# A change to a kernel

A Trainium2 kernel in Tile. Each change is traced through the code before it is run; then its result is given, and at the end why.

## The inputs

From the reference program:

~~~python
D_MODEL = 1024
BATCH = 1
SEQ = 512
DEPTH = 2
GRID_W = 64
CTX_LEN = 256
N_EVEN = (DEPTH + 1) // 2
N_ODD = DEPTH // 2
S5_WIDTH = D_MODEL // 2
S5_GROUP = 16
S5_GROUPS = S5_WIDTH // S5_GROUP
S5_STATE = 64
NA_WIDTH = D_MODEL - S5_WIDTH
NA_HEAD_DIM = 64
NA_HEADS = NA_WIDTH // NA_HEAD_DIM
NA_WIN_R = 8
NA_WIN_C = 16
IN_WIDTH = S5_WIDTH + 3 * NA_WIDTH
MIX_WIDTH = S5_WIDTH + NA_WIDTH
D_FF = 4 * D_MODEL
N_MOD = 6
EPS = 1e-6
NEG_INF = -1e30
kernel_name = 'hybrid_s5_natten_fnet_dit_trunk'
_drawn_inputs = setup_inputs
def setup_inputs(seed: int = 0) -> dict:
    key = jax.random.key(seed)
    ks = jax.random.split(key, 24)
    f32 = jnp.float32
    def nrm(k, shape, std):
        return jax.random.normal(k, shape, f32) * std
    G, P, H = S5_GROUPS, S5_STATE, S5_GROUP
    x = nrm(ks[0], (BATCH, SEQ, D_MODEL), 1.0)
    c = nrm(ks[1], (BATCH, D_MODEL), 1.0)
    ctx = nrm(ks[2], (BATCH, CTX_LEN, D_MODEL), 1.0)
    c_ctx = nrm(ks[3], (D_MODEL,), 1.0)
    w_mod = nrm(ks[4], (DEPTH, D_MODEL, N_MOD * D_MODEL), 0.5 * D_MODEL ** -0.5)
    b_mod = nrm(ks[5], (DEPTH, N_MOD * D_MODEL), 0.02)
    norm_g = 1.0 + nrm(ks[6], (DEPTH, 4, D_MODEL), 0.05)
    w_in = nrm(ks[7], (N_EVEN, D_MODEL, IN_WIDTH), D_MODEL ** -0.5)
    w_out_even = nrm(ks[8], (N_EVEN, MIX_WIDTH, D_MODEL), MIX_WIDTH ** -0.5)
    s5_lam_re = -0.5 + nrm(ks[9], (N_EVEN, 2, G, P), 0.01)
    s5_lam_im = math.pi * jnp.arange(P, dtype=f32) + nrm(ks[10], (N_EVEN, 2, G, P), 0.01)
    s5_log_dt = jax.random.uniform(ks[11], (N_EVEN, 2, G), f32, minval=math.log(1e-3), maxval=math.log(1e-1))
    s5_b_re = nrm(ks[12], (N_EVEN, 2, G, P, H), (2.0 * H) ** -0.5)
    s5_b_im = nrm(ks[13], (N_EVEN, 2, G, P, H), (2.0 * H) ** -0.5)
    s5_c_re = nrm(ks[14], (N_EVEN, 2, G, H, P), (2.0 * P) ** -0.5)
    s5_c_im = nrm(ks[15], (N_EVEN, 2, G, H, P), (2.0 * P) ** -0.5)
    s5_d = nrm(ks[16], (N_EVEN, S5_WIDTH), 1.0)
    s5_w_glu = nrm(ks[17], (N_EVEN, S5_WIDTH, S5_WIDTH), S5_WIDTH ** -0.5)
    na_rpb = nrm(ks[18], (N_EVEN, NA_HEADS, 2 * NA_WIN_R - 1, 2 * NA_WIN_C - 1), 0.1)
    w_fourier = nrm(ks[19], (N_ODD, D_MODEL, D_MODEL), D_MODEL ** -0.5)
    w_ff1 = nrm(ks[20], (DEPTH, D_MODEL, D_FF), D_MODEL ** -0.5)
    w_ff2 = nrm(ks[21], (DEPTH, D_FF, D_MODEL), D_FF ** -0.5)
    return {'x': x, 'c': c, 'ctx': ctx, 'c_ctx': c_ctx, 'w_mod': w_mod, 'b_mod': b_mod, 'norm_g': norm_g,
            'w_in': w_in, 'w_out_even': w_out_even, 's5_lam_re': s5_lam_re, 's5_lam_im': s5_lam_im,
            's5_log_dt': s5_log_dt, 's5_b_re': s5_b_re, 's5_b_im': s5_b_im, 's5_c_re': s5_c_re,
            's5_c_im': s5_c_im, 's5_d': s5_d, 's5_w_glu': s5_w_glu, 'na_rpb': na_rpb,
            'w_fourier': w_fourier, 'w_ff1': w_ff1, 'w_ff2': w_ff2}
def setup_inputs(seed=0):
    import zlib
    import numpy as np
    out = dict(_drawn_inputs(seed))
    spreads = {}
    factors = {'s5_lam_re': 8.0,
     's5_b_re': 3.148,
     's5_b_im': 3.249,
     's5_c_re': 3.163,
     's5_c_im': 3.212,
     'na_rpb': 8.0}
    for name, (base, spread) in spreads.items():
        noise = np.random.default_rng([zlib.crc32(name.encode()), seed]).standard_normal(out[name].shape)
        drawn = base * np.exp(spread * noise) if base else spread * noise
        out[name] = __import__('jax').numpy.asarray(drawn.astype(out[name].dtype))
    for name, factor in factors.items():
        out[name] = (out[name] * factor).astype(out[name].dtype)
    return out
~~~

## The kernel

This version passes the check below. Parts that the changes do not touch are left out, as marked.

~~~python
import math
from contextlib import ExitStack
import concourse.bass as bass
import concourse.tile as tile
from concourse import mybir
F32 = mybir.dt.float32
F32R = mybir.dt.float32r
U32 = mybir.dt.uint32
I32 = mybir.dt.int32
AF = mybir.ActivationFunctionType
ALU = mybir.AluOpType
AX = mybir.AxisListType
PSUM = bass.MemoryType.PSUM
DRAM = bass.MemoryType.DRAM
D = 1024
S = 512
# ... lines 17 to 19 left out
MULT, ADD, SUB, MAX, MIN = ALU.mult, ALU.add, ALU.subtract, ALU.max, ALU.min
# ... lines 21 to 24 left out
LN2B = math.log(2.0) - LN2A
TP1 = 6.28125
TP2 = 0.0019350051879882812
TP3 = 2.0 * math.pi - TP1 - TP2
class Weights:
# ... lines 30 to 33 left out
    def _tile(self, dt, tag, n0, n1):
        n = self.n[tag]
        self.n[tag] += 1
        pool = self.pools[tag][n % len(self.pools[tag])]
        t = pool.tile([128, self.SIZE], dt, tag=tag, name=f"{tag}{n}", bufs=self.pools[tag].count(pool))
        return t[:, 0:n0 * n1].rearrange("p (a b) -> p a b", a=n0)
    def raw(self, src, n0, n1):
        t = self._tile(F32, "wraw", n0, n1)
        if src is not None:
            self.nc.sync.dma_start(t, src)
# ... lines 44 to 56 stand in the diff
            self.nc.gpsimd.dma_start(t, src)
        return parts
def interleave(*gens):
    live = list(gens)
    while live:
        for g in list(live):
            for _ in range(g[1]):
# ... lines 64 to 68 left out
def chain(*gens):
    for g in gens:
        yield from g
def trunk(tc, I, out, dump=None):
    nc = tc.nc
    V, A, P, T, SY = nc.vector, nc.scalar, nc.gpsimd, nc.tensor, nc.sync
    es = ExitStack()
    def pool(name, bufs=1, side=None, space=None):
        if space is DRAM:
            return tc.tile_pool(name=name, bufs=bufs, space=space)
        kw = {} if space is None else {"space": space}
        return tc.tile_pool(name=name, bufs=bufs, side=side, reuse_waits="tile", **kw)
    def mm3(ps, lh, ll, rh, rl, start, stop):
        T.matmul(ps, lh, rh, start=start, stop=False)
        T.matmul(ps, lh, rl, start=False, stop=False)
        T.matmul(ps, ll, rh, start=False, stop=stop)
    with es:
        cst = es.enter_context(pool("cst"))
        sml = es.enter_context(pool("sml", bufs=4))
        drp = es.enter_context(pool("drp", space=DRAM))
        wp = es.enter_context(pool("wp", side="right"))
        bigp = es.enter_context(pool("bigp", side="right"))
        ps = es.enter_context(pool("ps", space=PSUM))
        W = Weights(nc, [wp, wp], [wp, wp])
        def ps_mm(nm="mm"):
# ... lines 94 to 101 stand in the diff
        SY.dma_start(K0, I["cst"])
        cT = K0[:, 0:16].rearrange("p (k c) -> p k c", c=2)
        bm1, bm0, ng = K0[:, 16:24], K0[:, 24:32], K0[:, 32:40]
        lam, ldt, sel = K0[:, 40:168].rearrange("p (c n) -> p c n", c=2), K0[:, 168:232], K0[0:4, 232:234]
        ident = cst.tile([128, 128], F32, name="ident")
# ... lines 107 to 112 stand in the diff
        P.memset(quart, 1 << 30)
        nidx = s5.tile([128, 98], I32, name="nidx")
        cs = cst.tile([128, 8, 2], F32, name="cs")
        csr = s5.tile([128, 8, 4], F32R, name="csr")
        A.activation(cs, cT, AF.Tanh, scale=0.5)
        V.tensor_scalar(cs, cs, 0.5, 0.5, MULT, ADD)
        V.tensor_tensor(cs, cs, cT, MULT)
        A.copy(csr[:, :, 0:2], cs)
        V.tensor_tensor(csr[:, :, 2:4], cs, csr[:, :, 0:2].bitcast(F32), SUB)
        def rstd(src, junk):
            ss = sml.tile([128, 1], F32, tag="ss", name="ss")
            A.activation(junk, src, AF.Square, accum_out=ss)
            ms = sml.tile([128, 1], F32, tag="ms", name="ms")
            P.tensor_scalar(ms, ss, 1.0 / D, EPS, MULT, ADD)
            r = sml.tile([128, 1], F32, tag="rstd", name="rstd")
            P.tensor_tensor(r, ms, mhalf, ALU.pow)
            return r
# ... lines 130 to 157 stand in the diff
        ch, cl = cc[:, 0], cc[:, 1]
        XY = s5.tile([128, 2, 64, 9], F32, name="XY")
        FK = s5.tile([128, 2, 64, 8], F32, name="FK")
        Fi = s5.tile([128, 32], I32, name="Fi")
        lam8 = s5.tile([128, 32], F32, name="lam8")
        dT = s5.tile([16, 32], F32, name="dT")
        def win(i):
            return W.pair(I["w_in"][0, :, i * 256:(i + 1) * 256].rearrange("(k p) n -> p k n", p=128), 8, 256)
        def proj(dst, wh, wl, xh, xl):
            for k in range(8):
                mm3(dst, wh[:, k], wl[:, k], xh[:, k], xl[:, k], k == 0, k == 7)
        stx = ExitStack()
        st1 = stx.enter_context(pool("st1"))
        wmp = stx.enter_context(pool("wmp", bufs=2))
        zp = stx.enter_context(pool("zp", bufs=2))
        def load_mod(k):
            wm = wmp.tile([128, 8, 2, 128], F32, tag="wm", name="wm")
            for s_, slot in enumerate((1, 0)):
                SY.dma_start(wm[:, :, s_], I["w_mod"][0, :, slot * D + k * 128: slot * D + (k + 1) * 128]
# ... lines 177 to 180 left out
        for t in range(6):
            src = I["xP"][t * 128:(t + 1) * 128] if t < 4 else I["ctx"][(t - 4) * 128:(t - 3) * 128]
            x_ = st1.tile([128, D], F32, name=f"xt{t}")
            (A if t % 2 else SY).dma_start(x_, src)
            xt.append(x_)
        wms[1] = load_mod(1)
        def cmul(dre, dim_, src, bre, bim, t1, t2):
            V.tensor_tensor(t1, src, bre, MULT)
            V.tensor_tensor(t2, src, bim, MULT)
            V.tensor_tensor(dre, t1[:, 0], t2[:, 1], SUB)
            V.tensor_tensor(dim_, t1[:, 1], t2[:, 0], ADD)
        with pool("s5t", side="right") as st:
# ... lines 193 to 219 left out
            nn, r, ab, sn, co = (small(n) for n in ("nn", "r", "ab", "sn", "co"))
# ... lines 221 to 277 left out
        Ac = s5.tile([128, 8, 2], F32, name="Ac")
        Bc = s5.tile([128, 8, 2], F32, name="Bc")
# ... lines 280 to 285 left out
        def mod_cols(k):
# ... lines 287 to 294 left out
            pg = ps_mm("gp")
# ... lines 296 to 313 left out
        for s_ in range(10):
# ... lines 315 to 318 left out
            if s_ >= 2:
                k = s_ - 2
                for mt in range(4):
                    wh, wl = wu[mt // 2]
                    cw = slice((mt % 2) * 128, (mt % 2) * 128 + 128)
# ... lines 324 to 334 left out
        for mt in range(4):
# ... lines 336 to 340 left out
            cw = slice((mt % 2) * 128, (mt % 2) * 128 + 128)
# ... lines 342 to 344 left out
        def qkv_gen():
            for grp in (4, 5, 6, 7, 2, 3):
                wh, wl = win(grp)
                kind = ("q", "k", "v")[grp // 2 - 1]
                half = grp % 2
                if kind in "qk":
                    for m in range(2):
                        mt = half * 2 + m
                        cw = slice(m * 128, m * 128 + 128)
# ... lines 354 to 365 left out
                else:
                    co = slice(half * 256, half * 256 + 256)
                    for t in range(4):
                        tk = slice(t * 128, (t + 1) * 128)
# ... lines 370 to 374 left out
                    for t in range(2):
                        tk = slice(t * 128, (t + 1) * 128)
# ... lines 377 to 443 left out
        def s5_scan(b):
# ... lines 445 to 472 left out
            def scan(z, dec):
                zf, df = z.rearrange("p c g n -> p c (g n)"), dec.rearrange("p g n -> p (g n)")
# ... lines 475 to 488 left out
            for d in range(2):
                rows = slice(d * 64, d * 64 + 64)
                cw = slice(2 * d, 2 * d + 64)
# ... lines 492 to 501 left out
            c0 = (b % 2) * 64
            A.copy(y8[:, :, c0:c0 + 64].rearrange("p t (g h) -> p t g h", g=4), py.rearrange("p g t h -> p t g h"))
            yield
            if b % 2:
                yt = ps_mm("yt").rearrange("p (t n) -> p t n", t=8)
                for t in range(8):
                    T.transpose(yt[:, t], y8[:, t], ident[0:64, 0:64])
                A.copy(gh[:, b // 2].rearrange("p (c r t) -> p t r c", c=8, r=8),
                       yt.rearrange("p t (r c) -> p t r c", r=8))
                yield
        def s5_gen():
            for b in range(8):
                yield from s5_scan(b)
                if b + 2 < 8:
                    yield from s5_params(b + 2)
        for b in range(2):
            for _ in s5_params(b):
                pass
        wd = drp.tile([8, 5, 8, 15, 8], F32, name="wd")
        for i in range(8):
            SY.dma_start(wd[i].rearrange("a h r c -> a (h r) c"),
                         bass.AP(I["rpb"].tensor, 7 - i, [[8, 5], [47, 120], [1, 8]]))
        interleave((s5_gen(), 1), (qkv_gen(), 1))
        sx.close()
        if dump:
            dump("y", gh)
            dump("qT", qT)
            dump("kT", kT)
        wp2 = es.enter_context(pool("wp2", side="right"))
        W.pools["whi"] = W.pools["wlo"] = [wp, wp, wp2]
# ... lines 532 to 538 stand in the diff
        ml = mixp.tile([128, 8, S], F32R, name="ml")
        nab = mx.enter_context(pool("nab"))
        RM = big("acc", F32, "RM")
        Rb = RM[:, 0:2048].rearrange("p (a h f) -> p a h f", a=4, h=8)
        for b in range(2):
            for r in range(8):
                p0 = b * 64 + r * 8
                SY.dma_start(Rb[p0:p0 + 8].rearrange("p a h f -> p (a h) f"),
                             wd[:, 1 - b:5 - b, :, 7 - r:15 - r].rearrange("i a h r c -> i (a h) (r c)"))
        msk = RM[:, 2048:2816].rearrange("p (v a f) -> p v a f", v=3, a=4)
        SY.dma_start(msk, I["mask"])
        Rv = Rb.rearrange("p a h f -> p h a f")
        N0, N1 = big("fh", F32, "N0"), big("fl", F32, "N1")
        bias = []
        for v, a0, na, bt in ((0, 1, 3, N0[:, 2048:3584]), (1, 0, 4, N0[:, 0:2048]), (2, 0, 3, N1[:, 0:1536])):
            bt = bt.rearrange("p (h n) -> p h n", h=8)
            P.tensor_tensor(bt.rearrange("p h (a f) -> p h a f", a=na), Rv[:, :, a0:a0 + na],
                            msk[:, v, None, a0:a0 + na].to_broadcast([128, 8, na, 64]), ADD)
            bias.append(bt)
# ... lines 558 to 560 left out
        def na_gen():
            cts = []
            for ct in range(4):
                if ct == 0:
                    slabs = [(0, 64, vl[0:64, 0]), (64, 128, vl[:, 1])]
                elif ct == 3:
# ... lines 567 to 569 left out
                bt = bias[0 if ct == 0 else 2 if ct == 3 else 1]
# ... lines 571 to 573 left out
            def scores(i):
                ct, h = divmod(i, 8)
                bt, nl, k0, _ = cts[ct]
# ... lines 577 to 585 left out
                nm = sml.tile([128, 1], F32, tag="nm", name="nm")
# ... lines 587 to 609 left out
            for i in range(38):
# ... lines 611 to 618 left out
                yield
        def glu_gen():
            gHL = big("acc", F32R, "gHL").rearrange("p (c k n) -> p c k n", c=2, k=4)
            gH, gL = gHL[:, 0], gHL[:, 1]
            for k in range(4):
                e1 = nab.tile([128, 512], F32, tag="e1", name="e1")
                e2 = ps_mm("e2")
# ... lines 626 to 629 left out
                A.activation(e2, e1, AF.Tanh, scale=math.sqrt(2.0 / math.pi))
                V.scalar_tensor_tensor(y, e2, 1.0, y, ADD, MULT)
                A.activation(y, y, AF.Copy, scale=0.25)
                split_to(gH[:, k], gL[:, k], y)
                yield
            wh, wl = W.pair(I["w_glu"].rearrange("(k p) n -> p k n", p=128), 4, 512)
            yield
            for m in range(4):
                pz = ps_mm("pz")
                for k in range(4):
                    mm3(pz, wh[:, k, m * 128:m * 128 + 128], wl[:, k, m * 128:m * 128 + 128], gH[:, k], gL[:, k],
                        k == 0, k == 3)
                tz = nab.tile([128, 512], F32, tag="e1", name="tz")
                A.activation(tz, pz, AF.Tanh)
# ... lines 644 to 659 stand in the diff
        mx.close()
        if dump:
            dump("mh", mh)
            dump("ml", ml)
        hp = es.enter_context(pool("hp"))
# ... lines 665 to 691 stand in the diff
        def act_tile(nm):
            return acts.tile([128, 514], F32R, tag="ah", name=nm + "h", bufs=6), \
                acts.tile([128, 514], F32R, tag="al", name=nm + "l", bufs=6)
        def small_tile(dt, nm):
            return acts.tile([128, 512], dt, tag="rl", name=nm, bufs=2)
        def load1(layer, c):
            return W.pair(I["w_ff1"][layer, :, c * 256:(c + 1) * 256].rearrange("(k p) n -> p k n", p=128), 8, 256)
        def load2(layer, p_, hf):
# ... lines 700 to 706 stand in the diff
                wh, wl = wo[2 * hf + k // 4]
# ... lines 708 to 736 stand in the diff
            acc = acc_tile("facc")
            act = {}
            def ff1(f, half=None):
                c = f // 2
                if c not in w1:
                    w1[c] = load1(layer, c)
# ... lines 743 to 751 stand in the diff
                rl = small_tile(F32, "rl")[:, 0:n1 - n0]
                A.activation(rl, pf, AF.Relu)
                A.activation(ah[:, n0:n1], rl, AF.Square)
                V.tensor_tensor(rl, rl, rl, MULT)
                V.tensor_tensor(al[:, n0:n1], rl, ah[:, n0:n1].bitcast(F32), SUB)
            def ff2(p_):
                ws = [load2(layer, p_, hf) for hf in range(2)]
                order = [(hf, t) for hf in range(2) for t in range(4)]
                if p_ == 7:
# ... lines 761 to 767 stand in the diff
                        mm3(pt, ah[:, tk], al[:, tk], ws[hf][0][:, j], ws[hf][1][:, j], j == 0, j == 3)
                    dst = acc[:, t, hf * 512:hf * 512 + 512]
                    if p_ == 0:
                        A.copy(dst, pt)
                    else:
                        V.tensor_tensor(dst, dst, pt, ADD)
                    if p_ == 7 and hf == 1:
                        residual(t, acc[:, t], G)
# ... lines 776 to 782 left out
            for p_ in range(8):
                if p_ < 7:
                    ff1(4 * p_ + 4)
                ff2(p_)
                for _ in range(5):
                    next(extra, None)
                if p_ < 7:
                    for f in range(3):
                        ff1(4 * p_ + 5 + f)
            for _ in extra:
                pass
# ... lines 794 to 859 stand in the diff
        SY.dma_start(hr.rearrange("t (o d) -> o t d", o=2), hd[257:512].rearrange("t (o d) -> o t d", o=2)[:, ::-1])
        stage1(3)
        WF = I["w_fourier"]
        wq = {}
        def stack3(src, o, hs, ls):
            n = src.shape[1]
            f = wkp.tile([128, 512], F32, tag="z", name="s3", bufs=2)
            P.memset(f[0:65], 0.0)
            rh = small_tile(F32R, "rh")[0:1, 0:n]
            A.copy(rh, src)
            for r in hs:
                A.copy(f[r:r + 1, 0:n], rh.bitcast(F32))
# ... lines 872 to 878 stand in the diff
            for o in range(2):
                SY.dma_start(wr[:, 2 * o:2 * o + 2], WF[o:512:2, cols].rearrange("(k p) n -> p k n", p=128))
            SY.dma_start(wv[1:128, 0], I["wfr"][1:255:2, cols])
# ... lines 882 to 888 stand in the diff
            V.tensor_tensor(wr, wr, wv, SUB)
            P.memset(wr[0:1, 0], 0.0)
# ... lines 891 to 918 stand in the diff
        SY.dma_start(h[:, 2], hd[128:256])
        SY.dma_start(h[:, 3], hr[127:255])
        oa = acc_tile("oa")
        def stage3(q, j):
            hi, lo, wn = wq[q]
            cols = slice(q * 256, q * 256 + 256)
            ka = slice(2 + j * 128, 130 + j * 128)
            kb = slice(258 + j * 128, 386 + j * 128)
            def cospart(dst, ks):
                for m_ in range(4):
                    mm3(dst, AB[m_][0][:, ks], AB[m_][1][:, ks], hi[:, m_], lo[:, m_], m_ == 0, False)
                T.matmul(dst, ny[:, ks], wn, start=False, stop=True)
            pq = ps_mm("pq")
            for m_ in range(4):
                mm3(pq[:, 0:256], AB[m_][0][:, kb], AB[m_][1][:, kb], hi[:, 4 + m_], lo[:, 4 + m_], m_ == 0, m_ == 3)
            qs = wkp.tile([128, 512], F32, tag="z", name="qs", bufs=2)[:, 0:256]
            A.copy(qs, pq[:, 0:256])
            pp = ps_mm("pp")
            cospart(pp[:, 0:256], ka)
            V.scalar_tensor_tensor(oa[:, 2 * j, cols], qs, -1.0, pp[:, 0:256], MULT, ADD)
            V.tensor_tensor(oa[:, 2 * j + 1, cols], qs, pp[:, 0:256], ADD)
            if j == 0:
# ... lines 941 to 973 stand in the diff
    a = {}
    a["xP"] = f(i["x"][0].reshape(8, 8, 8, D).transpose(1, 0, 2, 3).reshape(S, D))
    a["ctx"] = f(i["ctx"][0])
    a["w_mod"] = f(i["w_mod"])
    a["b_mod"] = f(i["b_mod"])
    a["norm_g"] = f(i["norm_g"])
    a["w_in"] = f(i["w_in"])
    a["ident"] = np.eye(128, dtype=np.float32)
    k0 = np.zeros((128, 234), np.float32)
    k0[:, 0:16] = np.stack([i["c"][0], i["c_ctx"]], -1).reshape(8, 128, 2).transpose(1, 0, 2).reshape(128, 16)
    k0[:, 16:24] = i["b_mod"][0, D:2 * D].reshape(8, 128).T
    k0[:, 24:32] = i["b_mod"][0, 0:D].reshape(8, 128).T
    k0[:, 32:40] = i["norm_g"][0, 0].reshape(8, 128).T
    k0[:, 40:104] = np.tile(i["s5_lam_re"][0].reshape(64, 64).T, (2, 1))
    k0[:, 104:168] = np.tile(i["s5_lam_im"][0].reshape(64, 64).T, (2, 1))
# ... lines 989 to 994 stand in the diff
    nidx = np.zeros((128, 98), np.int32)
    nidx[:, 0:66] = np.arange(66) - 1
    nidx[0:64, 66:98] = np.arange(32) - 32
    nidx[64:128, 66:98] = np.arange(32) + 64
    a["nidx"] = nidx
    a["rpb"] = f(np.pad(i["na_rpb"][0], ((0, 0), (0, 0), (8, 8))))
    cq = (8 * np.arange(2)[:, None, None] + np.arange(8)[None, None]) + np.zeros((2, 8, 8), int)
    ck = (8 * (np.arange(4)[:, None, None] - 1) + np.arange(8)[None, None]) + np.zeros((4, 8, 8), int)
    mk = np.zeros((128, 3, 256), np.float32)
    for v, ct in enumerate((0, 1, 3)):
        q, k = cq.reshape(-1, 1) + 16 * ct, ck.reshape(1, -1) + 16 * ct
        c0 = np.clip(q - 8, 0, 48)
        mk[:, v] = np.where((k >= c0) & (k < c0 + 16), 0.0, -1e30)
    a["mask"] = mk.reshape(128, 3, 4, 64)
# ... lines 1009 to 1011 left out
    def two_parts(t):
        t = t.astype(np.float32)
        m, e = np.frexp(t)
        hi = np.ldexp(np.rint(m * 4096.0) / 4096.0, e).astype(np.float32)
        return np.stack([hi, t - hi])
    def angle(p, q, n):
        return 2 * np.pi * ((p[:, None] * q[None]) % n) / n
    even, odd = 2 * np.arange(256), 2 * np.arange(256) + 1
# ... lines 1020 to 1023 left out
    td[:, 770:1026] = np.sin(angle(d, even, 1024))
    a["tabD"] = two_parts(td / 32.0)
    t = np.arange(512).reshape(8, 8, 8).transpose(1, 0, 2).reshape(-1)
# ... lines 1027 to 1031 left out
    al = np.zeros((1, 258), np.float32)
# ... lines 1033 to 1060 left out
~~~

## The check

Each version is built for the chip and then run in the instruction-level simulator with its race detector on. The run must end, and the outputs must be finite and agree with the reference within bounds. A version can fail by a data race, a semaphore race, a deadlock, NaN or inf, wrong values, a read of memory that it has not written, or a refusal by the build. The simulator fills memory that was never written with NaN and refuses most reads of bytes that still belong to an earlier tile. Tile gives a tile its slot at its first write; tiles of one tag take their slots in the order in which the code first writes them, while other ready work may be reordered; a deadlock over slots is found when the kernel is built. The race detector takes semaphore waits and drains, with what follows from them, as order. Queue order serves between TensorE's matmuls and transposes, except in the row-tile case below; on another engine it does not order a compute instruction's write after an earlier compute instruction's read, whatever the distance. It also counts as data races, when nothing orders them, two engines on one PSUM bank and 32-partition quadrant, reads included; two matmuls from different row tiles of one tiling mode into one bank and quadrant; and two Pool instructions in which different Q7 cores both read or both write the same 16 partitions, the cores being counted from each operand's start partition. A wait on an engine's compute instruction covers its earlier compute instructions. Most reads of SBUF or PSUM bytes last written under another tensor's name are refused, padding included.

## Change 1, to the kernel above

~~~diff
--- before.py
+++ after.py
@@ -44,13 +44,13 @@
         return t
     def slot(self, n0, n1):
         return self._tile(F32R, "whi", n0, n1), self._tile(F32R, "wlo", n0, n1)
-    def split(self, t, n0, n1):
-        hi, lo = self.slot(n0, n1)
+    def split(self, t, n0, n1, pair=None):
+        hi, lo = pair or self.slot(n0, n1)
         self.nc.scalar.copy(hi, t)
         self.nc.vector.tensor_tensor(lo, t, hi.bitcast(F32), SUB)
         return hi, lo
-    def pair(self, src, n0, n1):
-        return self.split(self.raw(src, n0, n1), n0, n1)
+    def pair(self, src, n0, n1, pair=None):
+        return self.split(self.raw(src, n0, n1), n0, n1, pair)
     def table(self, hi_lo, n0, n1):
         parts = self.slot(n0, n1)
         for t, src in zip(parts, hi_lo):
@@ -94,8 +94,8 @@
             return ps.tile([128, 512], F32, tag="mm", name=nm, bufs=6)
         def ps_t(nm="pt"):
             return ps.tile([128, 512], F32, tag="pt", name=nm, bufs=2)
-        def big(tag, dt, nm):
-            return bigp.tile([128, 4096], dt, tag=tag, name=nm)
+        def big(tag, dt, nm, n=4096):
+            return bigp.tile([128, n], dt, tag=tag, name=nm)
         sx = ExitStack()
         s5 = sx.enter_context(pool("s5", side="right"))
         K0 = s5.tile([128, 234], F32, name="K0")
@@ -107,6 +107,8 @@
         A.dma_start(ident, I["ident"])
         ones = cst.tile([128, 128], F32, name="ones")
         P.memset(ones, 1.0)
+        vec = cst.tile([128, 6, 8], F32, name="vec")
+        A.dma_start(vec, I["vec"])
         mhalf = cst.tile([128, 1], F32, name="mhalf")
         P.memset(mhalf, -0.5)
         quart = s5.tile([128, 1], I32, name="quart")
@@ -130,28 +132,44 @@
         def split_to(hi, lo, src):
             A.copy(hi, src)
             V.tensor_tensor(lo, src, hi.bitcast(F32), SUB)
-        def gemv_row(p, layer, slot, dst, norm, plus):
+        def gemv_sum(p, layer, slot, bias):
             acc = p.tile([128, D], F32, tag="gacc", name="gacc", bufs=1)
-            P.memset(acc, 0.0)
-            SY.dma_start(acc[0:1], I["b_mod"][layer:layer + 1, slot * D:(slot + 1) * D])
+            if bias:
+                P.memset(acc, 0.0)
+                SY.dma_start(acc[0:1], I["b_mod"][layer:layer + 1, slot * D:(slot + 1) * D])
             for k2 in range(4):
                 w = W.raw(I["w_mod"][layer, k2 * 256:(k2 + 1) * 256, slot * D:(slot + 1) * D]
                           .rearrange("(k p) n -> p k n", p=128), 2, D)
                 for j in range(2):
-                    V.scalar_tensor_tensor(acc, w[:, j], cs[:, 2 * k2 + j, 0:1], acc, MULT, ADD)
+                    cw = cs[:, 2 * k2 + j, 0:1]
+                    if bias or k2 or j:
+                        V.scalar_tensor_tensor(acc, w[:, j], cw, acc, MULT, ADD)
+                    else:
+                        V.tensor_scalar(acc, w[:, j], cw, None, MULT)
                 yield
-            if norm is not None:
-                SY.dma_start(dst, I["norm_g"][layer, norm:norm + 1].to_broadcast([128, D]))
+            return acc
+        def gemv_row(p, layer, slot, dst, norm, plus):
+            acc = yield from gemv_sum(p, layer, slot, True)
+            SY.dma_start(dst, I["norm_g"][layer, norm:norm + 1].to_broadcast([128, D]))
             for hf in range(2):
                 pg = ps_t("grow")
                 cols = slice(hf * 512, hf * 512 + 512)
                 T.matmul(pg, ones, acc[:, cols], start=True, stop=True)
-                if norm is None:
-                    A.copy(dst[:, cols], pg)
-                elif plus:
+                if plus:
                     V.scalar_tensor_tensor(dst[:, cols], pg, 1.0, dst[:, cols], ADD, MULT)
                 else:
                     V.tensor_tensor(dst[:, cols], pg, dst[:, cols], MULT)
+            yield
+        def gemv_cols(p, layer, slot, dst, b, g):
+            acc = yield from gemv_sum(p, layer, slot, False)
+            pg = ps_t("gcol")
+            for k in range(8):
+                T.matmul(pg[:, 2 * k:2 * k + 2], acc[:, k * 128:k * 128 + 128], ones[:, 0:2], start=True, stop=True)
+            if g is None:
+                V.tensor_tensor(dst, pg[:, 0:16:2], vec[:, b], ADD)
+            else:
+                V.scalar_tensor_tensor(dst, pg[:, 0:16:2], 1.0, vec[:, b], ADD, ADD)
+                V.tensor_tensor(dst, dst, vec[:, g], MULT)
             yield
         lh, ll = (big(t, F32R, n).rearrange("p (k n) -> p k n", k=8) for t, n in (("fh", "lh"), ("fl", "ll")))
         cc = big("acc", F32R, "cc").rearrange("p (c k n) -> p c k n", c=2, k=8)
@@ -532,7 +550,8 @@
         rowp = es.enter_context(pool("rowp", side="right"))
         def row(tag, nm):
             return rowp.tile([128, D], F32, tag=tag, name=nm)
-        G1, A2, B2 = row("ra", "G1"), row("rc", "A2"), row("rd", "B2")
+        G1 = row("ra", "G1")
+        A2, B2, A4, B4 = (rowp.tile([128, 8], F32, name=n) for n in ("A2", "B2", "A4", "B4"))
         mixx = ExitStack()
         mixp = mixx.enter_context(pool("mixp", side="right"))
         mh = mixp.tile([128, 8, S], F32R, name="mh")
@@ -644,16 +663,16 @@
                 V.scalar_tensor_tensor(tz, tz, 1.0, gh[:, m], ADD, MULT)
                 split_to(mh[:, m], ml[:, m], tz)
                 yield
-        def wout(i):
+        def wout(i, pair=None):
             hf, kk = divmod(i, 2)
             return W.pair(I["w_out"][kk * 512:kk * 512 + 512, hf * 512:hf * 512 + 512]
-                          .rearrange("(k p) n -> p k n", p=128), 4, 512)
+                          .rearrange("(k p) n -> p k n", p=128), 4, 512, pair)
         wo = {}
         def side_gen():
             yield from gemv_row(nab, 0, 2, G1, 1, False)
-            yield from gemv_row(nab, 0, 4, A2, 2, True)
-            yield from gemv_row(nab, 0, 3, B2, None, False)
-            for i in range(2):
+            yield from gemv_cols(nab, 0, 4, A2, 0, 4)
+            yield from gemv_cols(nab, 0, 3, B2, 1, None)
+            for i in range(3):
                 wo[i] = wout(i)
                 yield
         interleave((na_gen(), 2), (glu_gen(), 1), (side_gen(), 1))
@@ -665,27 +684,30 @@
         h = hp.tile([128, 4, D], F32, name="h")
         wkp = es.enter_context(pool("wkp"))
         def wide(nm):
-            return wkp.tile([128, D], F32, tag="rt", name=nm, bufs=3)
+            return wkp.tile([128, D], F32, tag="rt", name=nm, bufs=4)
         def residual(t, src, G):
             tm = wide("tm")
             V.scalar_tensor_tensor(tm, src, rstd(src, tm), G, MULT, MULT)
             V.tensor_tensor(h[:, t], h[:, t], tm, ADD)
-        def normed(t, Ar, Br):
+        def normed(t):
             m = wide("m")
-            V.scalar_tensor_tensor(m, h[:, t], rstd(h[:, t], m), Ar, MULT, MULT)
-            V.tensor_tensor(m, m, Br, ADD)
+            V.tensor_scalar(m, h[:, t], rstd(h[:, t], m), None, MULT)
             return m
-        def to_cols(t, n, hi, lo):
-            tk = slice(t * 128, t * 128 + 128)
-            for half in range(2):
-                pt = ps_t("ptn").rearrange("p (j n) -> p j n", j=4)
-                for j in range(4):
-                    k = half * 4 + j
-                    T.transpose(pt[:, j], n[:, k * 128:(k + 1) * 128], ident)
-                ks = slice(half * 4, half * 4 + 4)
-                split_to(hi[:, ks, tk], lo[:, ks, tk], pt)
-        def pair_tiles(name):
-            return [big(t, F32R, name + t).rearrange("p (k n) -> p k n", k=8) for t in ("fh", "fl")]
+        def halves(t):
+            return t.rearrange("p (c n) -> p c n", c=2)[:, :, 0:2048].rearrange("p c (k n) -> p c k n", k=8)
+        def to_cols(i, ns, Ac, Bc, hi, lo):
+            for k0 in range(0, 8, 2):
+                pt = ps_t("ptn").rearrange("p (j n) -> p j n", j=2)
+                for j in range(2):
+                    k = k0 + j
+                    for t in range(2):
+                        T.transpose(pt[:, j, t * 128:t * 128 + 128], ns[2 * i + t][:, k * 128:(k + 1) * 128], ident)
+                for j in range(2):
+                    k = k0 + j
+                    z = wkp.tile([128, 512], F32, tag="z", name="z", bufs=2)[:, 0:256]
+                    A.activation(hi[:, i, k], pt[:, j], AF.Identity, bias=Bc[:, k:k + 1], scale=Ac[:, k:k + 1])
+                    A.activation(z, hi[:, i, k].bitcast(F32), AF.Identity, bias=Bc[:, k:k + 1], scale=-1.0)
+                    V.scalar_tensor_tensor(lo[:, i, k], pt[:, j], Ac[:, k:k + 1], z, MULT, ADD)
         def acc_tile(name):
             return big("acc", F32, name).rearrange("p (t d) -> p t d", t=4)
         acts = None
@@ -700,7 +722,10 @@
             return W.pair(I["w_ff2"][layer, p_ * 512:(p_ + 1) * 512, hf * 512:(hf + 1) * 512]
                           .rearrange("(k p) n -> p k n", p=128), 4, 512)
         om = acc_tile("om")
-        fh, fl = pair_tiles("f0")
+        f0 = [big(t, F32R, "f0" + t, 4104) for t in ("fh", "fl")]
+        wox = ExitStack()
+        woe = wox.enter_context(pool("woe"))
+        wo[3] = wout(3, [woe.tile([128, 4, 512], F32R, name=n) for n in ("woh", "wol")])
         def wout_mm(t, hf):
             pt = ps_mm("po")
             for k in range(8):
@@ -708,29 +733,27 @@
                 tk = slice(t * 128, t * 128 + 128)
                 mm3(pt, mh[:, k, tk], ml[:, k, tk], wh[:, k % 4], wl[:, k % 4], k == 0, k == 7)
             A.copy(om[:, t, hf * 512:hf * 512 + 512], pt)
-        for t in range(4):
-            wout_mm(t, 0)
-            if t < 1:
-                wo[2] = wout(2)
-        wo[3] = wout(3)
-        for t in range(4):
-            SY.dma_start(h[:, t], I["xP"][t * 128:(t + 1) * 128])
+        fh, fl = halves(f0[0]), halves(f0[1])
         ns = {}
         w1 = {}
         for t in range(4):
-            wout_mm(t, 1)
-            if t == 2:
+            SY.dma_start(h[:, t], I["xP"][t * 128:(t + 1) * 128])
+        for t, hf in ((0, 0), (1, 0), (0, 1), (1, 1), (2, 0), (2, 1), (3, 0), (3, 1)):
+            wout_mm(t, hf)
+            if hf:
+                residual(t, om[:, t], G1)
+                ns[t] = normed(t)
+                if t == 1:
+                    to_cols(0, ns, A2, B2, fh, fl)
+            if (t, hf) == (3, 0):
                 w1[0] = load1(0, 0)
-            residual(t, om[:, t], G1)
-            ns[t] = normed(t, A2, B2)
-            if t:
-                to_cols(t - 1, ns[t - 1], fh, fl)
+        wox.close()
         mixx.close()
         acts = es.enter_context(pool("acts", side="right"))
         rw = es.enter_context(pool("rw"))
-        A1r, B1r = (rw.tile([128, D], F32, name=n) for n in ("A1r", "B1r"))
+        A1r = rw.tile([128, D], F32, name="A1r")
         G2 = rw.tile([128, D], F32, tag="rb", name="G2")
-        G3, A4, B4 = row("ra", "G3"), row("rc", "A4"), row("rd", "B4")
+        G3 = row("ra", "G3")
         if dump:
             dump("h0a", h)
         def mlp(layer, fh, fl, w1, G, late, extra, done, tail):
@@ -743,9 +766,11 @@
                 wh, wl = w1[c]
                 c0 = (f % 2) * 128
                 n0, n1 = (0, S) if half is None else (half * 256, half * 256 + 256)
+                hv_ = slice(0, 2) if half is None else slice(half, half + 1)
                 pf = ps_mm("pf")[:, 0:n1 - n0]
+                po = pf.rearrange("p (c n) -> p c n", n=256)
                 for k in range(8):
-                    mm3(pf, wh[:, k, c0:c0 + 128], wl[:, k, c0:c0 + 128], fh[:, k, n0:n1], fl[:, k, n0:n1], k == 0, k == 7)
+                    mm3(po, wh[:, k, c0:c0 + 128], wl[:, k, c0:c0 + 128], fh[:, hv_, k], fl[:, hv_, k], k == 0, k == 7)
                 if f not in act:
                     act[f] = act_tile("a")
                 ah, al = act[f]
@@ -761,7 +786,7 @@
                     tail()
                     order = [(hf, t) for t in range(4) for hf in range(2)]
                 for hf, t in order:
-                    pt = ps_mm("pff")
+                    pt = ps_t("pff") if p_ == 7 and t else ps_mm("pff")
                     for j in range(4):
                         ah, al = act[p_ * 4 + j]
                         tk = slice(t * 128, t * 128 + 128)
@@ -794,66 +819,80 @@
         hd = drp.tile([S, D], F32, name="hd")
         hr = drp.tile([255, D], F32, name="hr")
         hv = hd.rearrange("(r c i) d -> c r i d", c=8, i=8)
-        alt = wkp.tile([128, 258], F32, name="alt")
+        alt = rw.tile([1, 258], F32R, name="alt")
+        zero = rw.tile([1, 512], F32R, name="zero")
+        x256 = rw.tile([128, 2, 4], F32R, name="x256")
+        Bq = rw.tile([128, 5], F32, name="Bq")
         fo = {}
         def tables():
-            SY.dma_start(alt, I["alt"].to_broadcast([128, 258]))
-            fo["D"] = W.table([I["tabD"][c].rearrange("(k p) n -> p k n", p=128) for c in range(2)], 2, 1026)
+            al = wkp.tile([128, 512], F32, tag="z", name="al", bufs=2)[0:1, 0:258]
+            SY.dma_start(al, I["alt"])
+            A.copy(alt, al)
+            zf = wkp.tile([128, 512], F32, tag="z", name="zf", bufs=2)[0:1]
+            P.memset(zf, 0.0)
+            A.copy(zero, zf)
             fo["S"] = W.table([I["tabS"][c].rearrange("(k p) n -> p k n", p=128) for c in range(2)], 4, 514)
-            fo["G"] = pair_tiles("G")
+            fo["f"] = [big(t, F32R, "f1" + t, 4104) for t in ("fh", "fl")]
+        def fold_cols(q, E, m):
+            V.tensor_tensor(E[:, 1:512], m[:, 1:512], m[:, 1023:512:-1], ADD)
+            for i, op in enumerate((ADD, SUB)):
+                V.tensor_tensor(q[:, i, 1:256], E[:, 1:256], E[:, 511:256:-1], op)
+                V.tensor_tensor(q[:, i, 0:1], m[:, 0:1], m[:, 512:513], op)
+        def gemv_fold(p):
+            acc = yield from gemv_sum(p, 1, 0, True)
+            q, E = wide("qb").rearrange("p (c n) -> p c n", c=4), wide("Eb")
+            fold_cols(q, E, acc)
+            pg = ps_t("gfold")
+            for e in range(4):
+                T.matmul(pg[:, 2 * e:2 * e + 2], q[:, e // 2, (e % 2) * 128:(e % 2) * 128 + 128], ones[:, 0:2],
+                         start=True, stop=True)
+            A.activation(Bq[:, 0:4], pg[:, 0:8:2], AF.Copy, scale=math.sqrt(512.0))
+            T.matmul(pg[0:1, 8:10], E[:, 256:257], ones[:, 0:2], start=True, stop=True)
+            A.activation(Bq[0:1, 4:5], pg[0:1, 8:9], AF.Copy, scale=math.sqrt(512.0))
+            yield
         def fold(t):
             for b in range(2):
                 SY.dma_start(hv[2 * t + b], h[b * 64:b * 64 + 64, t])
-            m = normed(t, A1r, B1r)
+            m = wide("m")
+            V.scalar_tensor_tensor(m, h[:, t], rstd(h[:, t], m), A1r, MULT, MULT)
             eo = wide("eo").rearrange("p (c n) -> p c n", c=2)
-            V.tensor_tensor(eo[:, 0, 1:512], m[:, 1:512], m[:, 1023:512:-1], ADD)
+            q = wide("q4").rearrange("p (i n) -> p i n", i=4)
+            fold_cols(q, eo[:, 0], m)
             V.tensor_tensor(eo[:, 1, 1:512], m[:, 1:512], m[:, 1023:512:-1], SUB)
-            e256 = sml.tile([128, 1], F32, tag="e256", name="e256")
-            A.copy(e256, eo[:, 0, 256:257])
-            q = wide("q4").rearrange("p (i n) -> p i n", i=4)
-            for i, (c, op) in enumerate(((0, ADD), (0, SUB), (1, ADD), (1, SUB))):
-                V.tensor_tensor(q[:, i, 1:256], eo[:, c, 1:256], eo[:, c, 511:256:-1], op)
-            V.tensor_tensor(q[:, 0, 0:1], m[:, 0:1], m[:, 512:513], ADD)
-            V.tensor_tensor(q[:, 1, 0:1], m[:, 0:1], m[:, 512:513], SUB)
+            for i, op in enumerate((ADD, SUB)):
+                V.tensor_tensor(q[:, 2 + i, 1:256], eo[:, 1, 1:256], eo[:, 1, 511:256:-1], op)
             A.copy(q[:, 2, 0:1], eo[:, 1, 256:257])
             P.memset(q[:, 3, 0:1], 0.0)
-            fo[t] = q, e256
+            split_to(x256[:, 0, t:t + 1], x256[:, 1, t:t + 1], eo[:, 0, 256:257])
+            cw = slice(t * 1024, t * 1024 + 1024)
+            split_to(fo["f"][0][:, cw], fo["f"][1][:, cw], q.rearrange("p i n -> p (i n)"))
         def stage1(t):
-            q, e256 = fo[t]
-            Gh, Gl = fo["G"]
-            Th, Tl = fo["D"]
-            ab = []
-            for i in range(2):
-                eh = small_tile(F32R, "eh").rearrange("p (j n) -> p j n", j=4)
-                el = wkp.tile([128, 512], F32R, tag="z", name="el", bufs=2).rearrange("p (j n) -> p j n", j=4)
-                pt = ps_t("ptf").rearrange("p (j n) -> p j n", j=4)
-                for j in range(4):
-                    T.transpose(pt[:, j], q[:, 2 * i + j // 2, (j % 2) * 128:(j % 2) * 128 + 128], ident)
-                split_to(eh, el, pt)
-                ab += [(eh[:, 0:2], el[:, 0:2]), (eh[:, 2:4], el[:, 2:4])]
-            def tr(dst, a, c0, c1):
-                for k in range(2):
-                    mm3(dst, ab[a][0][:, k], ab[a][1][:, k], Th[:, k, c0:c1], Tl[:, k, c0:c1], k == 0, k == 1)
-            pg = ps_mm("pg")
-            tr(pg[:, 0:258], 0, 0, 258)
-            gt = wkp.tile([128, D], F32, tag="gacc", name="gt")[:, 0:258]
-            V.scalar_tensor_tensor(gt, alt, e256, pg[:, 0:258], MULT, ADD)
-            split_to(Gh[:, t, 0:256], Gl[:, t, 0:256], gt[:, 0:256])
-            pg = ps_mm("pg")
-            tr(pg[:, 0:256], 1, 258, 514)
-            split_to(Gh[:, t, 256:512], Gl[:, t, 256:512], pg[:, 0:256])
-            pg = ps_mm("pg")
-            tr(pg[:, 0:256], 3, 770, 1026)
-            tr(pg[:, 256:512], 2, 514, 770)
-            split_to(Gh[:, 4 + t], Gl[:, 4 + t], pg)
-            split_to(Gh[:, 4 + t, 0:1], Gl[:, 4 + t, 0:1], gt[:, 256:257])
+            Th, Tl = fo["S"]
+            if t == 0:
+                fo["P"] = [ps_mm("pst") for _ in range(5)]
+                for p_ in fo["P"]:
+                    T.matmul(p_, zero[:, 0:128], zero, start=True, stop=False)
+            ps4, nq = fo["P"][0:4], fo["P"][4]
+            def tr(dst, l, c0, c1):
+                T.matmul(dst, l[0], Th[:, t, c0:c1], start=False, stop=False)
+                T.matmul(dst, l[0], Tl[:, t, c0:c1], start=False, stop=False)
+                T.matmul(dst, l[1], Th[:, t, c0:c1], start=False, stop=False)
+            for e in range(8):
+                l = [f[:, t * 1024 + e * 128:t * 1024 + e * 128 + 128] for f in fo["f"]]
+                tr(ps4[e // 2][:, (e % 2) * 256:(e % 2) * 256 + 256], l, *((2, 258) if e < 4 else (258, 514)))
+                if e < 4:
+                    tr(nq[:, 264 + 2 * e:266 + 2 * e], l, 0, 2)
+            tr(nq[0:1, 0:258], [x256[:, c, t:t + 1] for c in range(2)], 0, 258)
+            if t == 3:
+                for p_ in fo["P"]:
+                    T.matmul(p_, zero[:, 0:128], zero, start=False, stop=True)
         def done0(t):
             if t:
                 stage1(t - 1)
             fold(t)
-        mlp(0, fh, fl, w1, G2, lambda: to_cols(3, ns[3], fh, fl), chain(
-            gemv_row(wkp, 0, 5, G2, 3, False), gemv_row(wkp, 1, 1, A1r, 0, True), gemv_row(wkp, 1, 0, B1r, None, False),
-            gemv_row(wkp, 1, 2, G3, 1, False), gemv_row(wkp, 1, 4, A4, 2, True), gemv_row(wkp, 1, 3, B4, None, False)),
+        mlp(0, fh, fl, w1, G2, lambda: to_cols(1, ns, A2, B2, fh, fl), chain(
+            gemv_row(rw, 0, 5, G2, 3, False), gemv_row(rw, 1, 1, A1r, 0, True), gemv_fold(rw),
+            gemv_row(rw, 1, 2, G3, 1, False), gemv_cols(rw, 1, 4, A4, 2, 5), gemv_cols(rw, 1, 3, B4, 3, None)),
             done0, tables)
         if dump:
             dump("h0b", h)
@@ -872,7 +911,7 @@
             for r in ls:
                 V.tensor_tensor(f[r:r + 1, 0:n], src, rh.bitcast(F32), SUB)
             A.copy(o, f[0:65, 0:n])
-        def mapw(q):
+        def mapw(q, pair=None):
             cols = slice(q * 256, q * 256 + 256)
             t = W.raw(None, 8, 256)
             wr, wv = t[:, 0:4], t[:, 4:8]
@@ -882,7 +921,7 @@
             SY.dma_start(wv[:, 1], I["wfr"][255:511:2, cols])
             SY.dma_start(wv[:, 2:4], I["wfr"][0:511:2, cols].rearrange("(k p) n -> p k n", p=128))
             P.memset(wv[0:1, 0], 0.0)
-            hi, lo = W.slot(8, 256)
+            hi, lo = pair or W.slot(8, 256)
             ws = wide("ws").rearrange("p (k n) -> p k n", k=4)
             V.tensor_tensor(ws, wr, wv, ADD)
             split_to(hi[:, 0:4], lo[:, 0:4], ws)
@@ -891,28 +930,51 @@
             split_to(hi[:, 4:8], lo[:, 4:8], wr)
             w5 = small_tile(F32, "w5")[0:1, 0:256]
             SY.dma_start(w5, WF[512:513, cols])
-            wn = wkp.tile([65, 256], F32R, tag="wn", name="wn", bufs=2)
+            wn = rw.tile([65, 256], F32R, tag="wn", name="wn", bufs=4)
             stack3(w5, wn, (0, 64), (32,))
             wq[q] = hi, lo, wn
+        fo["D"] = W.table([I["tabD"][c].rearrange("(k p) n -> p k n", p=128) for c in range(2)], 2, 1026)
+        mapw(0)
+        ps4, nq = fo["P"][0:4], fo["P"][4]
+        PE_ = [f[:, 0:1032].rearrange("p (e n) -> p e n", e=4) for f in fo["f"]]
+        PS_ = [f[:, 1032:2056].rearrange("p (e n) -> p e n", e=4) for f in fo["f"]]
+        for i in range(2):
+            pe = ps4[i].rearrange("p (e n) -> p e n", e=2)
+            V.tensor_tensor(pe[:, :, 0], pe[:, :, 0], Bq[:, 2 * i:2 * i + 2], ADD)
+            split_to(PE_[0][:, 2 * i:2 * i + 2, 2:258], PE_[1][:, 2 * i:2 * i + 2, 2:258], pe)
+        split_to(PE_[0][:, :, 0:2], PE_[1][:, :, 0:2], nq[:, 264:272].rearrange("p (e n) -> p e n", e=4))
+        V.tensor_tensor(nq[0:1, 2:3], nq[0:1, 2:3], Bq[0:1, 4:5], ADD)
+        p2 = [a[0:1, 0:258] for a in act_tile("p2")]
+        split_to(p2[0], p2[1], nq[0:1, 0:258])
+        for i in range(2):
+            split_to(PS_[0][:, 2 * i:2 * i + 2], PS_[1][:, 2 * i:2 * i + 2],
+                     ps4[2 + i].rearrange("p (e n) -> p e n", e=2))
+        mapw(1, [f[:, 2056:4104].rearrange("p (k n) -> p k n", k=8) for f in fo["f"]])
+        Th, Tl = fo["D"]
+        def feat(dst, X, e0, c0, n, row):
+            for k in range(2):
+                mm3(dst, Th[:, k, c0:c0 + n], Tl[:, k, c0:c0 + n], X[0][:, e0 + k], X[1][:, e0 + k],
+                    k == 0, k == 1 and not row)
+            if row:
+                T.matmul(dst, alt[:, c0:c0 + n], p2[0], start=False, stop=False)
+                T.matmul(dst, alt[:, c0:c0 + n], p2[1], start=False, stop=True)
         AB = []
-        Gh, Gl = fo["G"]
-        Th, Tl = fo["S"]
-        mapw(0)
         for m_ in range(4):
             ah, al = act_tile("ab")
-            ls = slice(m_ * 128, m_ * 128 + 128)
-            for c, c0, c1 in ((0, 0, 258), (1, 258, 514)):
-                pa = ps_mm("pa")[:, 0:c1 - c0]
-                for t in range(4):
-                    mm3(pa, Gh[:, 4 * c + t, ls], Gl[:, 4 * c + t, ls], Th[:, t, c0:c1], Tl[:, t, c0:c1], t == 0, t == 3)
-                split_to(ah[:, c0:c1], al[:, c0:c1], pa)
+            even, c = m_ < 2, (m_ % 2) * 128
+            pa = ps_mm("pa")[:, 0:258]
+            feat(pa, PE_, 0 if even else 2, c if even else 258 + c, 128, even)
+            split_to(ah[:, 0:258], al[:, 0:258], pa)
+            pa = ps_mm("pa")[:, 0:256]
+            feat(pa, PS_, 2 if even else 0, (770 if even else 514) + c, 128, False)
+            split_to(ah[:, 258:514], al[:, 258:514], pa)
             AB.append((ah, al))
         pn = ps_mm("pn")[0:1, 0:258]
-        for t in range(4):
-            mm3(pn, Gh[:, 4 + t, 0:1], Gl[:, 4 + t, 0:1], Th[:, t, 0:258], Tl[:, t, 0:258], t == 0, t == 3)
-        ny = wkp.tile([65, 258], F32R, name="ny")
+        feat(pn, PE_, 0, 256, 1, True)
+        ny = rw.tile([65, 258], F32R, name="ny")
         stack3(pn, ny, (0, 32), (64,))
-        mapw(1)
+        mapw(2)
+        mapw(3)
         SY.dma_start(h[:, 0], hd[0:128])
         SY.dma_start(h[0:1, 1], hd[256:257])
         SY.dma_start(h[1:128, 1], hr[0:127])
@@ -941,33 +1003,28 @@
                 p2 = ps_mm("p2")[0:2, 0:256]
                 cospart(p2, slice(0, 2))
                 A.copy(oa[0:1, 1, cols], p2[0:1])
-        stage3(0, 0)
-        stage3(0, 1)
-        mapw(2)
-        stage3(1, 0)
-        stage3(1, 1)
-        mapw(3)
-        fh, fl = pair_tiles("f1")
+        fh, fl = halves(fo["f"][0]), halves(fo["f"][1])
         ns, w1 = {}, {}
-        for j in range(2):
-            stage3(2, j)
-            stage3(3, j)
-            if j == 0:
+        for q in range(4):
+            stage3(q, 0)
+        for q in range(4):
+            stage3(q, 1)
+            if q == 0:
                 w1[0] = load1(1, 0)
-            for t in (2 * j, 2 * j + 1):
-                residual(t, oa[:, t], G3)
-                ns[t] = normed(t, A4, B4)
-        for t in range(2):
-            to_cols(t, ns[t], fh, fl)
+            if q < 2:
+                residual(q, oa[:, q], G3)
+                ns[q] = normed(q)
+            if q == 1:
+                to_cols(0, ns, A4, B4, fh, fl)
+        for t in range(2, 4):
+            residual(t, oa[:, t], G3)
+            ns[t] = normed(t)
         if dump:
             dump("h1a", h)
-        def late1():
-            for t in range(2, 4):
-                to_cols(t, ns[t], fh, fl)
         def put(t):
             SY.dma_start(out[t * 128:t * 128 + 128], h[:, t])
         G4 = rw.tile([128, D], F32, tag="rb", name="G4")
-        mlp(1, fh, fl, w1, G4, late1, gemv_row(wkp, 1, 5, G4, 3, False), put, lambda: None)
+        mlp(1, fh, fl, w1, G4, lambda: to_cols(1, ns, A4, B4, fh, fl), gemv_row(rw, 1, 5, G4, 3, False), put, lambda: None)
 def prepare(i):
     import numpy as np
     f = np.ascontiguousarray
@@ -989,6 +1046,9 @@
     k0[:, 168:232] = i["s5_log_dt"][0].reshape(1, 64)
     k0[0:4, 232:234] = np.tile(np.eye(2), (2, 1))
     a["cst"] = k0
+    vec = [i["b_mod"][l, sl * D:(sl + 1) * D] for l, sl in ((0, 4), (0, 3), (1, 4), (1, 3))]
+    vec += [i["norm_g"][0, 2], i["norm_g"][1, 2]]
+    a["vec"] = f(np.stack(vec).reshape(6, 8, 128).transpose(2, 0, 1))
     bc = np.stack([i["s5_b_re"][0], i["s5_b_im"][0],
                    i["s5_c_re"][0].transpose(0, 1, 3, 2), i["s5_c_im"][0].transpose(0, 1, 3, 2)])
     a["s5bc"] = f(bc.reshape(4, 2, 8, 4, 64, 16).transpose(4, 2, 0, 1, 3, 5))
~~~

### Trace

1. Hunks in order.
- `split`/`pair`: optional destination pair.
- `big`: width argument.
- `vec` [128,6,8] in `cst`.
- `gemv_sum`, `gemv_row`, `gemv_cols`: tag `gacc`, `ps_t` banks.
- `rowp`: `A2,B2,A4,B4` become [128,8].
- `wout`/`side_gen`: three weight pairs are preloaded.
- `wide` bufs 3 to 4; `normed`, `halves`, `to_cols` rewritten.
- `f0` tiles 4104 wide; `woe` holds `wo[3]`; output loop reordered.
- `rw` gets the small tiles.
- `ff1` reads a [2,256] moving view; `ff2(7)` uses `ps_t` for t>0.
- Fourier: token transform first, in five held PSUM banks, then the feature transform; `mapw(1)` goes into the `f1` tiles.
- `stage3` reordered; `prepare` adds `vec`.

2. `gemv_cols`. `acc[:, k*128:k*128+128]` is stationary and `ones[:, 0:2]` moving, so `pg[p, 2k]` is the sum over partitions for feature k*128+p. `pg[:, 0:16:2]` is [128,8]. The host builds `vec` by `reshape(6, 8, 128).transpose(2, 0, 1)`, the same p,k order. Rows 0,1,2,3 are slots (0,4),(0,3),(1,4),(1,3), and 4,5 are `norm_g[0,2]`, `norm_g[1,2]`. The calls use (0,4), (1,None), (2,5), (3,None), which match. With bias off, the first trip writes `acc` whole by `V.tensor_scalar(acc, w[:, j], cw, None, MULT)`, so nothing unwritten is read. Eight `start=True` matmuls share a bank; the Trainium skill's PSUM page says only bits are cleared, and no group continues, so earlier columns survive.

3. `to_cols`. Four transposes fill `pt` [128,2,256]. Then hi = round(A·pt+B), z = B−hi, lo = A·pt+z, which is the residual. `scalar_tensor_tensor` has one PSUM tensor, `pt`; `z` is SBUF. `halves` takes 4104 = 2·2052 and keeps 2048 of each half, giving [128,2,8,256]. In `ff1`, `fh[:, hv_, k]` is [128,2,256] or [128,1,256], and `po` splits the same way. Half 0 needs only `to_cols(0,...)`.

4. Can `rt` run out? After t=3 of the output loop `ns[2]` and `ns[3]` live on until `late`. `gemv_fold` takes `qb` and `Eb`: four at worst. `fold` takes m, eo, q beside a released `tm`. Four slots serve.

5. Weight slots, rotation of three. Let the glu pair be g; wo0, wo1, wo2 are g+1..g+3, and wo2 reuses the residue of the glu pair, requested about round 6 and consumed by round 9, while `wo[0]` comes after three gemvs of five yields. `load1(0,0)` is g+4, the residue of wo0; it is written after `wout_mm(3,0)`, wo0's last use. Later: S = a, after the two `ws` of `ff2(7)`, so three live. D = a+1 and mapw0 = a+2 reuse the `ws` pairs; mapw2 = a+3 reuses S after `stage1(3)`; mapw3 = a+4 reuses D after the `feat` calls; `load1(1,0)` = a+5 reuses mapw0 after `stage3(0,1)`. With two residues in `wp` and one in `wp2`, every request follows the release in code order. No cycle.

6. PSUM slots. `fo["P"]` takes five of six `mm` banks in `done0(1)`. Which mm requests follow while they are held? `ps_t("pff") if p_ == 7 and t` moves the remaining outputs off; the extras have at most 30 yields, spent by p_=5 or 6, and use `ps_t` anyway. The next `ps_mm` is `pa`, after all reads of the five. This closes.

7. Accumulation in the held banks. `T.matmul(p_, zero[:, 0:128], zero, start=True, stop=False)` writes 512 columns on 128 partitions with zeros and sets every bit. All later `tr` calls use `start=False` and add. Columns: `ps4` gets 0:256 or 256:512; `nq` gets 264..272 for e<4 and 0:258 on partition 0. These are disjoint, and the M=1 write adds onto zero. The K=1 matmuls start at partition 0 and the others use K=128, so no two row tiles at different rows meet in one bank.

8. Fourier maths. Old cosine-even took q0 with table 0:258, odd q1 with 258:514, sine-even q3 with 770, sine-odd q2 with 514. New: `feat(pa, PE_, 0 if even else 2, ...)` and `feat(pa, PS_, 2 if even else 0, (770 if even else 514) + c, ...)`: e index 2 of `PS_` is q3. These agree. The x256 term multiplies `alt` and appears only for even, as before. The old overwrite of the zero sine column by the Nyquist value met a zero weight row, since `P.memset(wr[0:1, 0], 0.0)` remains; now that row is simply zero.

9. Bias through the transform. B is constant over tokens, so only frequency 0 receives it. `ka = slice(2 + j * 128, ...)` and `cospart(p2, slice(0, 2))` for row 256 put frequency 0 at column 2. `pe[:, :, 0]` is that column since `ps4` holds 2:258, and `nq[0:1, 2:3]` is it for the x256 row. The factor sqrt(512) is 512 times a table scale of 1/sqrt(512), which `tabD`'s 1/32 leaves for `tabS`; the `tabS` lines are left out. Column 0, at token frequency 256, gets zero. `Bq[:, 2i:2i+2]` matches e = 2i, 2i+1.

10. Reuse inside `f1`. q occupies 0:4096; after `stage1(3)` `PE_` takes 0:1032, `PS_` 1032:2056 and mapw1 2056:4104. All 258 columns of `PE_` are written: 2:258 from `ps4`, 0:2 from `nq[:, 264:272]`. Is mapw1 destroyed by layer 1's columns? Half 0 is 0:2048, below 2056, and half 1 (2052:4100) is written in `late`, after `stage3(1,1)`. `to_cols(0)` comes after every `feat`. Safe.

11. Unwritten reads: `E[:, 0]` is never written, and `fold_cols` reads E from 1 up. `eo[:, 1, 0]` is not read either. `qb` is read only at i = 0,1, all 256 columns written. `alt` and `zero` are copied from fully written `z` tiles; `alt[:, 256:257]` lies in 258.

12. `stage3` order. All four j=0 calls fill `oa[:, 0]` and `oa[:, 1]`, row 256 included, before `residual(0)`; all j=1 calls precede `residual(2)`. `wn` has four slots for four live maps. `ah`/`al` hold p2 plus four AB of six.

13. Space in bytes, taking SIZE as 2056 (its line is left out). Output phase: wp 49344, bigp 49216, wp2 16448, rowp 4224, mixp 32768, hp 16384, wkp 20480, woe 16384: 205248, plus about 2 KB of constants and `sml` tiles, against about 212,800. MLP phase: mixp and woe are replaced by acts 29056 and rw about 20.6 KB, about 207.8 KB in all. `wox.close()` comes before `rw` opens on that side. The s5 phase grows by 256 bytes; its total cannot be formed.

14. Nothing found fails. The riskiest new access is the `start=False` accumulation into five long-held banks, closed by the full-width zero matmul and by `ps_t("pff")`. What remains is unseen space in the omitted pools and the `tabS` scale. The forecast is a pass.

Verdict before the run: it passes the check (chance of passing: 82 in 100).

### Result

The version passed the check.

## Why change 1 passed

A near version deadlocked:

~~~text
DeadlockException: Deadlock detected!
Tile qs_6982 (needed by I-6983, InstTensorCopy from kernel.py::990) is waiting for a slot of tag 'z' of pool 'wkp' (bufs=2); all of that tag's slots are held by s3_6927, s3_6955.
Tile whi49_7186 (needed by I-7188, InstTensorCopy from kernel.py::49) is waiting for a slot of tag 'whi' of pool 'wp' (bufs=2); all of that tag's slots are held by whi46_6741, whi48_6942.
Tile wn_6926 (needed by I-6934, InstTensorCopy from kernel.py::906) is waiting for a slot of tag 'wn' (without tag= or offset=, a tile's tag is its name) of pool 'rw' (bufs=2); all of that tag's slots are held by wn_6753, wn_6796.
[cut]
~~~

From that version to this one:

~~~diff
--- before.py
+++ after.py
@@ -821,4 +821,5 @@
         hv = hd.rearrange("(r c i) d -> c r i d", c=8, i=8)
         alt = rw.tile([1, 258], F32R, name="alt")
+        zero = rw.tile([1, 512], F32R, name="zero")
         x256 = rw.tile([128, 2, 4], F32R, name="x256")
         Bq = rw.tile([128, 5], F32, name="Bq")
@@ -828,4 +829,7 @@
             SY.dma_start(al, I["alt"])
             A.copy(alt, al)
+            zf = wkp.tile([128, 512], F32, tag="z", name="zf", bufs=2)[0:1]
+            P.memset(zf, 0.0)
+            A.copy(zero, zf)
             fo["S"] = W.table([I["tabS"][c].rearrange("(k p) n -> p k n", p=128) for c in range(2)], 4, 514)
             fo["f"] = [big(t, F32R, "f1" + t, 4104) for t in ("fh", "fl")]
@@ -868,10 +872,10 @@
                 fo["P"] = [ps_mm("pst") for _ in range(5)]
                 for p_ in fo["P"]:
-                    V.memset(p_, 0.0)
+                    T.matmul(p_, zero[:, 0:128], zero, start=True, stop=False)
             ps4, nq = fo["P"][0:4], fo["P"][4]
             def tr(dst, l, c0, c1):
                 T.matmul(dst, l[0], Th[:, t, c0:c1], start=False, stop=False)
                 T.matmul(dst, l[0], Tl[:, t, c0:c1], start=False, stop=False)
-                T.matmul(dst, l[1], Th[:, t, c0:c1], start=False, stop=(t == 3))
+                T.matmul(dst, l[1], Th[:, t, c0:c1], start=False, stop=False)
             for e in range(8):
                 l = [f[:, t * 1024 + e * 128:t * 1024 + e * 128 + 128] for f in fo["f"]]
@@ -880,4 +884,7 @@
                     tr(nq[:, 264 + 2 * e:266 + 2 * e], l, 0, 2)
             tr(nq[0:1, 0:258], [x256[:, c, t:t + 1] for c in range(2)], 0, 258)
+            if t == 3:
+                for p_ in fo["P"]:
+                    T.matmul(p_, zero[:, 0:128], zero, start=False, stop=True)
         def done0(t):
             if t:
@@ -924,5 +931,5 @@
             w5 = small_tile(F32, "w5")[0:1, 0:256]
             SY.dma_start(w5, WF[512:513, cols])
-            wn = rw.tile([65, 256], F32R, tag="wn", name="wn", bufs=2)
+            wn = rw.tile([65, 256], F32R, tag="wn", name="wn", bufs=4)
             stack3(w5, wn, (0, 64), (32,))
             wq[q] = hi, lo, wn
~~~

Four maps are now live at once. `mapw(0)` to `mapw(3)` all run before the first `stage3`, and each leaves a `wn` tile that `cospart` reads in both `stage3(q, 0)` and `stage3(q, 1)`. The old order made maps 2 and 3 only after `stage3(0, 1)` and `stage3(1, 1)`, so two slots served.

The near version kept `bufs=2`. Its message shows `wn_6926`, the third map's tile, waiting on `wn_6753` and `wn_6796`. Their last readers stand in `stage3`. The `z` tiles `s3_6927` and `s3_6955` are held, since `A.copy(o, f[0:65, 0:n])` for the third map needs `wn_6926`, and that for the fourth needs the `wn` tile after it. `qs_6982` of the first `stage3` waits for a `z` slot behind them, which closes the cycle. `whi49_7186`, the `load1(1, 0)` tile, only waits behind it: `whi46_6741` and `whi48_6942` belong to maps 0 and 3, whose last readers stand in `stage3`.

`tag="wn", name="wn", bufs=4` removes the wait. The deciding rule, that a tile waits while all slots of its tag are held, comes from the message. The build gave no program, so nothing reaches a chip.

The other differing lines replace `V.memset(p_, 0.0)` by a zero matmul and move `stop=True` to a closing zero matmul. The Trainium skill's PSUM page allows either seeding on trn2; the old seeding with `bufs=4` is not run.

The trace in hindsight. The forecast was right. Step 12 decided it: "`wn` has four slots for four live maps", with the map weight slots in step 5. Step 14 named the PSUM accumulation as riskiest, while the near run broke on `wn`.

Step 5 is false in "requested about round 6": four yields precede the glu `W.pair`, so it is round 5. Step 13 is false in "grows by 256 bytes": `vec` adds 6·8·4 = 192, and the `fh` and `fl` slots, sized to their largest tile, add 8·4 = 32 each, but the `e256` tag that leaves `sml` gives back 4·32 = 128, so it grows by 128.

Steps 9 and 13 rested on left-out lines, the `tabS` scale and `SIZE`. The pass settles the table scale and the space for the simulator's build.

To carry over. When a reorder builds several items before their first consumer, count how many tiles of every tag each item keeps until its last reader, small side tiles such as `wn` included, and compare that with the tag's `bufs`.
